# A change to a kernel

A Trainium2 kernel in Tile. Each change is traced through the code before it is run; then its result is given, and at the end why.

## The inputs

From the reference program:

~~~python
D_MODEL = 2048
BATCH = 1
SEQ = 256
DEPTH = 2
N_A_LAYERS = DEPTH // 2
N_B_LAYERS = DEPTH - N_A_LAYERS
RMS_EPS = 1e-6
E_A = D_MODEL
POOL_WINDOWS = (2, 4, 8, 16)
N_POOL_GROUPS = len(POOL_WINDOWS)
POOL_GROUP_DIM = E_A // N_POOL_GROUPS
HEAD_DIM = 128
HEADS_PER_GROUP = D_MODEL // HEAD_DIM
DILATED_PAIRS = ((128, 1), (512, 4), (2048, 16))
N_DIL_GROUPS = len(DILATED_PAIRS)
E_B = HEADS_PER_GROUP * HEAD_DIM
ROPE_THETA = 10000.0
NEG_INF = -1e30
N_A_LAYERS_2 = DEPTH // 2
N_B_LAYERS_2 = DEPTH - N_A_LAYERS_2
GM_WIDTH = 2 * D_MODEL
GM_GROUPS = 16
GM_GROUP_DIM = GM_WIDTH // GM_GROUPS
CHUNK = 128
N_HEADS = 16
QK_NOPE_DIM = 128
QK_ROPE_DIM = 64
V_HEAD_DIM = 128
Q_LORA_RANK = 512
KV_LORA_RANK = 512
ATTN_WIDTH = N_HEADS * V_HEAD_DIM
Q_BLOCK = 128
EPS = 1e-6
_drawn_inputs = setup_inputs
def setup_inputs(seed=0):
    out = dict(first_inputs(seed))
    for name, value in second_inputs(seed + 1).items():
        if name != "x":
            out[name + "_2"] = value
    return out
def setup_inputs(seed=0):
    import zlib
    import numpy as np
    out = dict(_drawn_inputs(seed))
    spreads = {}
    factors = {'norm_kv': 3.822,
     'norm_b': 3.725,
     'ada_b_2': 3.884,
     'norm_g_2': 8.0,
     'a_ln_g_2': 8.0,
     'a_ln_b_2': 8.0,
     'a_b_s_2': 3.958,
     'kv_ada_b_2': 8.0,
     'kv_norm_g_2': 8.0,
     'kv_g_kva_2': 23.758,
     'kv_g_kn_2': 24.285,
     'kv_g_kr_2': 27.996,
     'b_g_qa_2': 8.0,
     'b_g_qn_2': 26.569,
     'b_g_qr_2': 30.241}
    for name, (base, spread) in spreads.items():
        noise = np.random.default_rng([zlib.crc32(name.encode()), seed]).standard_normal(out[name].shape)
        drawn = base * np.exp(spread * noise) if base else spread * noise
        out[name] = __import__('jax').numpy.asarray(drawn.astype(out[name].dtype))
    for name, factor in factors.items():
        out[name] = (out[name] * factor).astype(out[name].dtype)
    return out
~~~

## The kernel

This version passes the check below. Parts that the changes do not touch are left out, as marked.

~~~python
import math
from contextlib import ExitStack
import numpy as np
import concourse.bass as bass
import concourse.tile as tile
from concourse import mybir
from concourse._compat import with_exitstack
F32 = mybir.dt.float32
F32R = mybir.dt.float32r
AF = mybir.ActivationFunctionType
OP = mybir.AluOpType
AX = mybir.AxisListType
PSUM = bass.MemoryType.PSUM
P = 128
D = 2048
S = 256
T = 2
NB = 512
KT = D // P
EPS = 1e-6
# ... lines 21 to 23 left out
CK = 2
LAG = 2
AHEAD = 4
FETCH = 3
_VEC = [
# ... lines 29 to 40 left out
def tile_kernel(ctx: ExitStack, tc: tile.TileContext, A: dict, out: bass.AP):
    ctx.enter_context(tc.manual_schedule())
    nc = tc.nc
    act, dve, pe, pool, sp = nc.scalar, nc.vector, nc.tensor, nc.gpsimd, nc.sync
    const = ctx.enter_context(tc.tile_pool(name="const", bufs=1))
    big = ctx.enter_context(tc.tile_pool(name="big", bufs=6))
    wp = ctx.enter_context(tc.tile_pool(name="wp", bufs=5))
# ... lines 48 to 53 left out
    sc_p = scx.enter_context(tc.tile_pool(name="sc", bufs=1, space=PSUM))
    dram = ctx.enter_context(tc.tile_pool(name="dram", bufs=1, space=bass.MemoryType.DRAM))
# ... lines 56 to 62 left out
    def B16(dt, name):
        return big.tile([P, 16, 256], dt, tag="b16", name=name)
    def T2(name, dt=F32):
        return t2.tile([P, NB], dt, tag="t2", name=name)
    def ST(name):
        return st.tile([P, 16], F32, tag="st", name=name)
# ... lines 69 to 75 left out
    def nm(s):
        uid[0] += 1
        return f"{s}_{uid[0]}"
    PLAN = []
    def plan(W, n0, K=KT, nn=NB, wk0=0, first=(), k0=0):
        k, i = k0, 0
        while k < K:
            n = first[i] if i < len(first) else min(CK, K - k)
            kk = (wk0 + k) % CK
            PLAN.append((W[n0 // nn, (wk0 + k) // CK, :, kk:kk + n, :], n, nn))
            k += n
            i += 1
    def spans(cuts):
        return list(zip((0, *cuts), (*cuts, KT)))
    def plan_pair(W0, n0, W1, n1, *cuts):
        for ka, kb in spans(cuts):
            plan(W0, n0, kb, k0=ka)
            plan(W1, n1, kb, k0=ka)
    w_in_a, w_grp_a, w_out_a = A["w_in_a"], A["w_grp_a"], A["w_out_a"]
    w_in_b, w_out_b = A["w_in_b"], A["w_out_b"]
    a_w_in, a_w_out = A["a_w_in_2"], A["a_w_out_2"]
    b_w_in, w_uq, w_ukv, w_out2 = A["b_w_in_2"], A["b_w_uq_2"], A["kv_w_ukv_2"], A["b_w_out_2"]
    GW = 2 * D
    plan(w_in_a, 0, first=(1, 1))
    NFIRST = len(PLAN)
    plan(w_in_a, NB)
    for g in range(4):
        plan(w_in_a, D + g * NB)
        plan(w_grp_a, g * NB, K=4)
        if g + 2 < 4:
            plan(w_in_a, (g + 2) * NB)
    for j in range(4):
        plan(w_out_a, j * NB)
    for W in (A["w_k"], A["w_v"]):
        for hq in range(4):
            plan(W, hq * NB)
    L1 = [(0, 0), (1, 0), (2, 0), (3, 0), (0, 1), (1, 1), (2, 1), (3, 1), (0, 2), (1, 2), (2, 2),
          (0, 3), (1, 3), (2, 3), (3, 3), (3, 2)]
    for g, hq in L1:
        plan(w_in_b, g * D + hq * NB)
# ... lines 116 to 123 stand in the diff
            plan(a_w_in, (4 * half + jj) * NB)
        for jj in range(4):
# ... lines 126 to 134 stand in the diff
        if kind == "z":
            plan(b_w_in, NB + hq * NB)
        for b in range(2 if kind != "z" else 0):
            if kind == "q":
                plan(w_uq, (2 * hq + b) * 384, K=4, nn=384)
            else:
                plan(w_ukv, (2 * hq + b) * NB, K=4)
    plan_pair(w_out2, 0, w_out2, NB, 8, 12)
    plan(w_out2, 2 * NB)
    plan(w_out2, 3 * NB)
    vec = const.tile([P, NVEC], F32, name="vec")
    sp.dma_start(vec, A["vecT"])
    xT = B16(F32, "xT")
# ... lines 148 to 152 left out
    ident = const.tile([P, P], F32, name="ident")
    mhalf = const.tile([P, 16], F32, name="mhalf")
    dve.memset(mhalf, -0.5)
    def rstd(ssq, w, n, name):
        ms = ST(nm(name + "_ms"))
        dve.tensor_scalar(ms[:, :w], ssq, 1.0 / n, EPS, op0=OP.mult, op1=OP.add)
        r = ST(nm(name + "_r"))
        pool.tensor_tensor(r[:, :w], ms[:, :w], mhalf[:, :w], op=OP.pow)
        return r
    clk = {"s": 0, "c": 0, "dma": 0, "hi": 0, "ahead": AHEAD, "rate": 0.0, "due": 0.0, "head": 0, "ada": 0}
    tasks = {}
    raws, parts = {}, {}
    def after(d, fn):
        tasks.setdefault(clk["s"] + d, []).append(fn)
    trq, headq, slow = [], [], []
    ready = set()
    def when(d, keys, fn):
        def go():
# ... lines 171 to 175 left out
    def through(d, name, fill, use):
        def go():
            pt = trp(nm(name))
            fill(pt)
            after(1, lambda: use(pt))
        if d:
            after(d, lambda: trq.append(go))
        else:
            trq.append(go)
    def after_each(d, *fns):
        for i, fn in enumerate(fns):
            after(d + i, fn)
    def fetch(c):
        src, nk, nn = PLAN[c]
# ... lines 190 to 192 left out
        w = wp.tile([P, CK * NB], F32, tag="wraw", name=nm("wraw"), bufs=5)
# ... lines 194 to 216 left out
    def begin():
# ... lines 218 to 220 left out
        lows = []
# ... lines 222 to 250 left out
    def mm3(p, hH, hL, k, t, wh, wl, j, nn, start, stop):
        ts = slice(t * P, (t + 1) * P)
# ... lines 253 to 255 left out
    class Stream:
        def __init__(self, names, H, L, K, order, nn=NB, lag=0):
            self.H, self.L, self.K, self.order, self.nn, self.lag = H, L, K, order, nn, lag
            self.ws = []
            self.names, self.ps = names, [None] * len(names)
        def __len__(self):
            return len(self.order) + self.lag
        def step(self, i):
            n = len(self.order)
            begin()
            if i < n:
                self.ws.append(take())
            todo = [(i, j, t) for j in range(CK) for t in range(T)] if not self.lag else \
                   [(i, j, 0) for j in range(CK)] + [(i - self.lag, j, 1) for j in range(CK)]
            for ii, j, t in todo:
                if 0 <= ii < n and j < self.order[ii][2]:
                    b, k0, _ = self.order[ii]
                    if self.ps[b] is None:
                        self.ps[b] = [acc(nm(self.names[b])) for _ in range(T)]
                    mm3(self.ps[b][t], self.H, self.L, k0 + j, t, *self.ws[ii], j, self.nn,
                        k0 + j == 0, k0 + j == self.K - 1)
            end()
    def chunks(K, first=()):
        o, k = [], 0
        while k < K:
            n = first[len(o)] if len(o) < len(first) else min(CK, K - k)
            o.append((0, k, n))
            k += n
        return o
    def proj(hH, hL, K, name, nn=NB, first=()):
        s = Stream([name], hH, hL, K, chunks(K, first), nn)
        for i in range(len(s)):
            s.step(i)
        return s.ps[0]
    def pair_order(*cuts):
        return [(b, k, CK) for ka, kb in spans(cuts) for b in (0, 1) for k in range(ka, kb, CK)]
    def proj2(names, H, L, cuts, done):
        s = Stream(names, H, L, KT, pair_order(*cuts))
        last = max(i for i, o in enumerate(s.order) if o[0] == 0)
# ... lines 295 to 299 left out
    def split_to(H, L, src):
        act.activation(H, src, AF.Copy)
        dve.tensor_sub(L, src, H.bitcast(F32))
    def transpose_block(src, name):
        pt = trp(nm(name))
        for j in range(4):
            pe.transpose(pt[:, j, :], src[:, j * P:(j + 1) * P], ident)
        return pt
    def tr_then(d, src, name, fn):
        def fill(pt):
            for j in range(4):
                pe.transpose(pt[:, j, :], src[:, j * P:(j + 1) * P], ident)
        through(d, name, fill, fn)
    def bcast_rows(ap, n):
        return bass.AP(tensor=ap.tensor, offset=ap.offset, ap=[[0, P], [1, n]])
    sc = const.tile([P, D], F32, tag="silu_c", name="silu_c")
    ada = {}
    def ada_init():
        sp.dma_start(sc, bcast_rows(A["c_2"][0], D))
        after(2, lambda: act.activation(sc, sc, AF.Silu))
    adaw = (A["ada_w0"], A["ada_w1"])
    gates = []
# ... lines 322 to 333 stand in the diff
        ada[key] = d
        bias = V(key + "_b")
        def part(j, half):
            clk["ada"] += 1
            if phase["name"] == "room" and clk["ada"] % 3:
                w = phase["pool"].tile([P, CK * NB], F32, tag="araw", name=nm("araw"))
            else:
                w = wp.tile([P, CK * NB], F32, tag="wraw", name=nm("araw"), bufs=5)
            sp.dma_start(w, W[n0 // P + j, half])
            def mul():
                dve.tensor_tensor_reduce(out=w, in0=w, in1=sc[:, half * 1024:(half + 1) * 1024], scale=1.0,
                                         scalar=d[:, j:j + 1] if half else bias[:, j:j + 1],
                                         op0=OP.mult, op1=OP.add, accum_out=d[:, j:j + 1])
# ... lines 347 to 363 stand in the diff
    open_phase("room", 2)
    hH, hL = B16(F32R, "haH"), B16(F32R, "haL")
    xk = [slice(k, k + n) for _, k, n in chunks(KT, (1, 1))]
    band = PC("band")[:, :1536].rearrange("p (g t) -> p g t", g=4)
    xn = big.tile([P, T, D], F32, tag="b16", name="x_nat")
    for c in range(5):
        fetch(c)
    clk["dma"] = 5
    ssq = ST("ssq_x")
    inv = ST("inv_a")
    def x_load(t):
        sp.dma_start(xn[:, t, :], A["x"][0, t * P:(t + 1) * P, :])
    def x_stat(t, j0):
        for j in (j0, j0 + 1):
            act.activation(T2(nm("junk")), xn[:, t, j * NB:(j + 1) * NB], AF.Square,
                           accum_out=ssq[:, 4 * t + j:4 * t + j + 1])
# ... lines 380 to 395 left out
    def u_evac(g, ps, d):
# ... lines 397 to 400 left out
        def copy():
            for t in range(T):
                u = T2(nm("u"))
                act.activation(u, ps[t], AF.Copy, scale=inv[:, t:t + 1])
                us.append(u)
# ... lines 406 to 422 left out
    def gate_grp(g):
        sb = T2(nm("scale_b"))
        sp.dma_start(sb, bcast_rows(A["scale_a"][0, g * NB:(g + 1) * NB], NB))
        ps = proj(hH, hL, KT, f"ga{g}")
# ... lines 427 to 430 left out
        def scale():
# ... lines 432 to 439 left out
        for t in range(T):
            ts = slice(t * P, (t + 1) * P)
# ... lines 442 to 456 left out
    kvH, kvL = B16(F32R, "kvH"), B16(F32R, "kvL")
    bH, bL = B16(F32R, "hbH"), B16(F32R, "hbL")
    ssq1 = ST("ssq_x1")
    def oa_block(j):
        js = slice(j * NB, (j + 1) * NB)
        ks = slice(4 * j, 4 * j + 4)
# ... lines 463 to 467 left out
        ps = proj(yH, yL, KT, f"oa{j}")
        def add():
            for t in range(T):
                dve.tensor_add(xbs[t], ps[t], xbs[t])
# ... lines 472 to 477 left out
        def norms(t, pt):
            ts = slice(t * P, (t + 1) * P)
            tmps = []
            for gname, H in (("norm_kv", kvH), ("norm_b", bH)):
                tmp = T2(nm("hx")).rearrange("p (a b) -> p a b", a=4)
# ... lines 483 to 485 left out
            def lows():
                for tmp, H, L in zip(tmps, (kvH, bH), (kvL, bL)):
                    dve.tensor_sub(L[:, ks, ts], tmp, H[:, ks, ts].bitcast(F32))
# ... lines 489 to 513 left out
    def rope_block(ps, name, key, dst):
        for t in range(T):
            def go(t=t):
                a = rope_evac(ps[t], t, rope, name)
                def out(pt):
                    act.activation(dst(t), pt, AF.Copy)
                    ready.add((key, t))
# ... lines 521 to 524 left out
    vv = big.tile([P, T, D], F32, tag="b16", name="v1")
# ... lines 526 to 530 left out
        ps = proj(kvH, kvL, KT, f"v{hq}")
        def v_evac(ps=ps, hq=hq):
# ... lines 533 to 536 left out
    mH, mL = B16(F32R, "mgH"), B16(F32R, "mgL")
    qTs, sgs, os_ = {}, {}, {}
    def merge(hq):
# ... lines 540 to 542 left out
        for t in range(T):
            ts = slice(t * P, (t + 1) * P)
            tr_then(1 + t, o[t], "mgtr", lambda pt, ts=ts: split_to(mH[:, 4 * hq:4 * hq + 4, ts], mL[:, 4 * hq:4 * hq + 4, ts], pt))
    def head1(d, hq, hh):
        h = 4 * hq + hh
        hs = slice(hh * P, (hh + 1) * P)
        scale = 1.0 / math.sqrt(P)
        qT = qTs[hq]
        sm, ps = [None] * T, [None] * T
# ... lines 552 to 555 left out
            ps[t] = sc_p.tile([P, 1024], F32, tag="sc", name=nm("a1sc"))
# ... lines 557 to 567 left out
        def expo(t):
            n = 3 * P * (t + 1)
            act.activation(sm[t][:, :n], sm[t][:, :n], AF.Exp, scale=scale, bias=s[0][:, 2 + t:3 + t],
                           accum_out=s[0][:, 4 + t:5 + t])
        def add(t):
            nk = P * (t + 1)
            e = sm[t][:, :nk]
            for g in range(1, 3):
                dve.tensor_add(e, e, sm[t][:, g * nk:(g + 1) * nk])
            if t == 1:
                dve.reciprocal(s[0][:, 6:8], s[0][:, 4:6])
# ... lines 579 to 592 left out
        def norm(po):
            if hq in sgs:
# ... lines 595 to 598 left out
                def fill(pt):
                    for t in range(T):
                        pe.transpose(pt[:, t, :], m[:, t, :], ident)
# ... lines 602 to 623 left out
    for g, hq in L1:
# ... lines 625 to 635 left out
        else:
            ps = proj(bH, bL, KT, f"q{g}_{hq}")
            q = t4.tile([P, 4, 256], F32, tag="t4", name=nm("qT"))
            qTs.setdefault(hq, []).append(q)
            rope_block(ps, "qr", ("q", g, hq), lambda t, q=q: q[:, :, t * P:(t + 1) * P])
            if g == 2:
                for hh, d in enumerate(HEADS[hq]):
                    head1(d, hq, hh)
                clk["rate"] = (0.22, 0.22, 0.0, 0.3)[hq]
    def gmod(key, gname):
        g = ada[key]
        dve.scalar_tensor_tensor(g, ada[key], 1.0, V(gname), op0=OP.add, op1=OP.mult)
        return g
# ... lines 649 to 705 stand in the diff
    class Ob:
        def __init__(self, j, d):
            self.j, self.js = j, slice(j * NB, (j + 1) * NB)
            self.xf = {}
            after(d, self.load) if d else self.load()
        def load(self):
            self.gf = T2(nm("gf"))
            sp.dma_start(self.gf, bcast_rows(A["norm_f"][self.js], NB))
            self.xb = [T2(nm("xb")) for _ in range(T)]
            for t in range(T):
                sp.dma_start(self.xb[t], x1d[t * P:(t + 1) * P, self.js])
        def evac(self, p, t):
            j, xb = self.j, self.xb[t]
            dve.tensor_add(xb, p, xb)
            act.activation(p, xb, AF.Square, accum_out=ssq2[t][:, j:j + 1])
            xf = self.xf[t] = T2(nm("xf"))
# ... lines 722 to 745 stand in the diff
        gm0.append(gmod("sc0", "norm_g0"))
    after(12, ob_gmod)
    after(11, lambda: obs.append(Ob(0, 0)))
    after(14, lambda: obs.append(Ob(1, 0)))
    proj2(["ob0", "ob1"], mH, mL, (8, 12), lambda b, ps: obs[b].whole(ps))
    open_phase("room", 2)
# ... lines 752 to 774 stand in the diff
        sp.dma_start(wsT, A["wsT"])
    def tri_ws():
        pool.affine_select(wsT, wsT, pattern=[[0, 16], [1, P]], compare_op=OP.is_ge, fill=0.0, base=0,
# ... lines 778 to 784 stand in the diff
        for t in range(T):
            dve.bn_aggr(ln[:, 2 * t:2 * t + 2], bst[t].rearrange("p a b -> p (a b)"))
        for t in range(T):
            dve.tensor_scalar(lnv[:, t:t + 1], ln[:, 2 * t + 1:2 * t + 2], EPS, None, op0=OP.add)
        pool.tensor_tensor(lnr[:, :T], lnv[:, :T], mhalf[:, :T], op=OP.pow)
    after(3, ln_stats)
    b_s = V("b_s")
    def ln_block(j, d):
        js = slice(j * NB, (j + 1) * NB)
        lg, lb = T2(nm("lng")), T2(nm("lnb"))
        def load():
            sp.dma_start(lg, bcast_rows(A["a_ln_g_2"][0, js], NB))
            sp.dma_start(lb, bcast_rows(A["a_ln_b_2"][0, js], NB))
# ... lines 798 to 803 left out
    def mix_block(j, ps):
        js = slice(j * NB, (j + 1) * NB)
        us = []
        def gelu():
            for t in range(T):
                u = T2(nm("gu"))
                act.activation(u, ps[t], AF.Gelu_apprx_tanh)
                us.append(u)
        def mix(t, pt):
            pm = pt.rearrange("p a b -> p (a b)")
            for g in range(2):
                gs = slice(g * 256, (g + 1) * 256)
                pe.matmul(pm[:, gs], wsT[:, 2 * j + g, :], vg[t][:, js][:, gs], start=True, stop=True)
        def mul(t, pt):
            v, pm = vg[t][:, js], pt.rearrange("p a b -> p (a b)")
            for g in range(2):
                gs = slice(g * 256, (g + 1) * 256)
                dve.scalar_tensor_tensor(v[:, gs], pm[:, gs], b_s[:, 2 * j + g:2 * j + g + 1], us[t][:, gs],
                                         op0=OP.add, op1=OP.mult)
# ... lines 823 to 834 stand in the diff
                act.activation(ps[t], ps[t], AF.Square, accum_out=s[:, t:t + 1])
                cs.append(c)
        def scale():
            for t in range(T):
                act.activation(cs[t], cs[t], AF.Copy, scale=r[0][:, t:t + 1])
        def gain(t, pt):
            ts = slice(t * P, (t + 1) * P)
            tmp = T2(nm("hx")).rearrange("p (a b) -> p a b", a=4)
            dve.tensor_mul(tmp, pt, V(gname).unsqueeze(2).to_broadcast([P, 4, P]))
            split_to(H[:, :, ts], L[:, :, ts], tmp)
        def tr():
            for t in range(T):
                tr_then(0, cs[t], name + "tr", lambda pt, t=t: gain(t, pt))
        after_each(1, copy, lambda: r.append(rstd(s[:, :T], T, 512, name)), scale, lambda: None, tr)
        return H, L
    def z_evac(hq, ps):
        def silu():
            zs[hq] = [T2(nm("sz")) for _ in range(T)]
            for t in range(T):
                act.activation(zs[hq][t], ps[t], AF.Silu)
            ready.add(("z", hq))
        after(1, silu)
    zs = {}
    ssq4 = [ST(f"ssq_x4{t}") for t in range(T)]
    x4d = dram.tile([S, D], F32, name="x4d")
    x5d = dram.tile([S, D], F32, name="x5d")
    class Go:
        def __init__(self, half, j, d):
            self.half, self.j, self.js = half, j, slice(j * NB, (j + 1) * NB)
            after(d, self.load)
        def load(self):
            self.gt = T2(nm("gate"))
            sp.dma_start(self.gt, bcast_rows(gates[0][0, self.js], NB))
            self.xb = [T2(nm("xb")) for _ in range(T)]
            for t in range(T):
                sp.dma_start(self.xb[t], (x4d if self.half else x3d)[t * P:(t + 1) * P, self.js])
        def evac(self, p, t):
            xb, yb = self.xb[t], T2(nm("yb"))
            dve.tensor_mul(yb, p, self.gt)
            if self.half == 0:
                dve.scalar_tensor_tensor(xb, xb, inv1[t][:, 0:1], yb, op0=OP.mult, op1=OP.add)
            else:
# ... lines 877 to 898 stand in the diff
        z = [T2(nm("gz")) for _ in range(T)]
        def silu():
            for t in range(T):
                act.activation(z[t], ps[t], AF.Silu)
        def mul():
            for t in range(T):
                dve.tensor_mul(z[t], z[t], vg[t][:, js])
        after_each(1, silu, mul)
        for t in range(T):
            ts = slice(t * P, (t + 1) * P)
            tr_then(4 + t, z[t], "gytr", lambda pt, ts=ts: split_to(gH[:, 4 * jj:4 * jj + 4, ts], gL[:, 4 * jj:4 * jj + 4, ts], pt))
    ln_block(0, 4)
    gms = []
    for half in range(2):
        clk["rate"] = 0.5
        for jj in range(4):
# ... lines 915 to 917 left out
            mix_block(j, proj(hH, hL, KT, f"gu{j}"))
        gH, gL = B16(F32R, f"gyH{half}"), B16(F32R, f"gyL{half}")
        clk["rate"] = 0.75
        for jj in range(4):
            gz_evac(4 * half + jj, proj(hH, hL, KT, f"gz{4 * half + jj}"), gH, gL)
        clk["rate"] = 0.4
        if half == 0:
            for j in range(4):
                go = Go(0, j, 4)
                if j == 3:
                    ln_block(4, 4)
# ... lines 929 to 934 stand in the diff
    after(8, go_gmod)
    for j in range(3):
# ... lines 937 to 947 stand in the diff
        if spare:
            return spare.pop(0)
        return t4.tile([P, 4, 256], dt, tag="t4", name=nm(name))
    pc = PC("pc2")
    rope2 = pc[:, 0:256].rearrange("p (t c d) -> p t c d", t=T, c=2)
    gr = pc[:, 256:384].rearrange("p (i d) -> p i d", i=2)
    rt = pc[:, 384:896].rearrange("p (i t c d) -> p i t c d", i=2, t=T, c=2)
    mc0, mc1 = pc[:, 896:1024], pc[:, 1024:1280]
    krT = pc[0:64, 1280:1536]
    def consts_2():
        sp.dma_start(mc0, A["cmask0"])
        sp.dma_start(mc1, A["cmask1"])
        sp.dma_start(rope2, A["rope2"])
        sp.dma_start(gr[:, 0, :], bcast_rows(A["kv_g_kr_2"], 64))
        sp.dma_start(gr[:, 1, :], bcast_rows(A["b_g_qr_2"][0], 64))
    def rope_gain():
        for i in range(2):
            for t in range(T):
# ... lines 966 to 988 stand in the diff
    wh = wl = None
    for k0 in (0, KT // 2):
        begin()
        if k0 == 0:
            wh, wl = take()
        for k in range(k0, k0 + KT // 2):
            pe.matmul(pk[:64, :256], wh[:, k, :], kvH[:, k, :], start=k == 0, stop=False)
            pe.matmul(pk[:64, :256], wl[:, k, :], kvH[:, k, :], start=False, stop=False)
            pe.matmul(pk[:64, :256], wh[:, k, :], kvL[:, k, :], start=False, stop=k == KT - 1)
# ... lines 998 to 1016 left out
    def kr_rope():
        for t in range(T):
            k, r = kr["k"][t], kr["r"][:, t:t + 1]
            dve.scalar_tensor_tensor(k[:, 128:192], k[:, 0:64], r, rt[:, 0, t, 0, :], op0=OP.mult, op1=OP.mult)
            dve.scalar_tensor_tensor(k[:, 192:224], k[:, 32:64], r, rt[:, 0, t, 1, 0:32], op0=OP.mult, op1=OP.mult)
            dve.scalar_tensor_tensor(k[:, 224:256], k[:, 0:32], r, rt[:, 0, t, 1, 32:64], op0=OP.mult, op1=OP.mult)
            dve.tensor_add(k[:, 128:192], k[:, 128:192], k[:, 192:256])
        through(2, "krtr", kr_tr2, kr_out)
    def kr_tr2(pt):
        for t in range(T):
            pe.transpose(pt[:64, t, :], kr["k"][t][:, 128:192], ident)
    def kr_out(pt):
        act.activation(krT.rearrange("p (t n) -> p t n", t=T), pt[:64, :T, :], AF.Copy)
# ... lines 1030 to 1035 stand in the diff
        qs = [phase["pool"].tile([P, 4, 192], F32, tag="t3", name=nm("q2")) for _ in range(T)]
        s = ST(nm("q2s"))
        rr, ns, as_ = [], [], []
        def part(b, ps):
            def copy():
                for t in range(T):
                    p2 = ps[t][:, :384].rearrange("p (h d) -> p h d", h=2)
                    act.activation(qs[t][:, 2 * b:2 * b + 2, :], p2, AF.Copy)
                    jk = T2(nm("junk"))[:, :384].rearrange("p (h d) -> p h d", h=2)
                    act.activation(jk, p2, AF.Square)
                    dve.tensor_reduce(s[:, 4 * t + 2 * b:4 * t + 2 * b + 2], jk[:, :, :P], axis=AX.X, op=OP.add)
                    dve.tensor_reduce(s[:, 8 + 4 * t + 2 * b:8 + 4 * t + 2 * b + 2], jk[:, :, P:], axis=AX.X, op=OP.add)
            after(1, copy)
# ... lines 1049 to 1071 left out
            def out(pt):
                act.activation(qs_[hq][0][:, :, t * P:(t + 1) * P], pt, AF.Copy, scale=V("g_qn"))
                ready.add(("qn", hq, t))
            tr_then(0, ns[t], "q2tr", out)
        def rtr(t):
            def fill(pr):
                for h in range(4):
                    pe.transpose(pr[:64, h, :], as_[t][:, h * 64:(h + 1) * 64], ident)
            def out(pr):
                act.activation(qs_[hq][1][:, :, t * P:(t + 1) * P], pr[:64], AF.Copy)
                ready.add(("qr", hq, t))
# ... lines 1083 to 1087 left out
    vv = big.tile([P, T, D], F32, tag="b16", name="v2")
    kT = B16(F32, "kT2")
    def ukv_pair(hq):
        kn = [T2(nm("kn")) for _ in range(T)]
        ks = ST(nm("kss"))
        def part(b, ps):
# ... lines 1094 to 1119 left out
            def out(pt, t=t):
                act.activation(kT[:, 4 * hq:4 * hq + 4, t * P:(t + 1) * P], pt, AF.Copy, scale=V("g_kn"))
                ready.add(("kn", hq, t))
# ... lines 1123 to 1127 left out
    def head2(d, hq, hh):
        h = 4 * hq + hh
        hs = slice(hh * P, (hh + 1) * P)
        scale = 192.0 ** -0.5
        x = {}
        def score():
            psc = x["psc"] = sd_p.tile([P, 4, P], F32, tag="sd", name=nm("a3sc")).rearrange("p a b -> p (a b)")
            qnT, qrT = qs_[hq]
            for t in range(T):
                ts = slice(t * P, (t + 1) * P)
# ... lines 1138 to 1140 left out
        def top():
            sm, s = x["sm"], x["s"] = T2(nm("a3sm")), ST(nm("a3s"))
            for t in range(T):
                nk = P * (t + 1)
                dve.tensor_tensor_reduce(out=sm[:, t * P:t * P + nk], in0=x["psc"][:, t * P:t * P + nk], in1=(mc0, mc1)[t],
                                         scale=1.0, scalar=-3e38, op0=OP.add, op1=OP.max, accum_out=s[:, t:t + 1])
# ... lines 1147 to 1168 left out
        def norm():
# ... lines 1170 to 1174 left out
            if count[hq] == 4:
                for t in range(T):
                    ts = slice(t * P, (t + 1) * P)
# ... lines 1178 to 1193 left out
    class O2:
        def __init__(self, j, d):
            self.js = slice(j * NB, (j + 1) * NB)
            after(d, self.load)
# ... lines 1198 to 1203 left out
        def evac(self, p, t):
            xb, yb = self.xb[t], T2(nm("yb"))
            dve.tensor_mul(yb, p, self.gt)
            dve.tensor_add(xb, xb, yb)
            sp.dma_start(out[0, t * P:(t + 1) * P, self.js], xb)
        def whole(self, ps):
            for t in range(T):
                after(1 + t, lambda t=t: self.evac(ps[t], t))
# ... lines 1212 to 1258 left out
def _layout(inp):
    col = lambda v: v.reshape(-1, P).T
    ab, kb = inp["ada_b_2"], inp["kv_ada_b_2"]
    vecs = {
        "norm_a": inp["norm_a"][0], "norm_kv": inp["norm_kv"], "norm_b": inp["norm_b"][0],
        "norm_g0": inp["norm_g_2"][0], "norm_g1": inp["norm_g_2"][1], "kv_norm_g": inp["kv_norm_g_2"],
        "sh0_b": ab[0, :D], "sc0_b": ab[0, D:2 * D], "sh1_b": ab[1, :D], "sc1_b": ab[1, D:2 * D],
        "ga0_b": ab[0, 2 * D:], "ga1_b": ab[1, 2 * D:], "kvsh_b": kb[:D], "kvsc_b": kb[D:],
        "g_kva": inp["kv_g_kva_2"], "g_qa": inp["b_g_qa_2"][0],
        "g_kn": inp["kv_g_kn_2"], "g_qn": inp["b_g_qn_2"][0],
    }
    cols = [inp["a_b_s_2"][0].T if n == "b_s" else col(vecs[n]) for n, _ in _VEC]
    return {
        "vecT": np.ascontiguousarray(np.concatenate(cols, 1)),
        "xT": np.ascontiguousarray(inp["x"][0].T.reshape(KT, P, S).transpose(1, 0, 2)),
        "ada_w0": _ada_tiles(inp["ada_w_2"][0]), "ada_w1": _ada_tiles(inp["ada_w_2"][1]),
        "kv_ada_w": _ada_tiles(inp["kv_ada_w_2"]),
# ... lines 1276 to 1281 stand in the diff
_WEIGHTS = ["w_in_a", "w_grp_a", "w_out_a", "w_k", "w_v", "w_in_b", "w_out_b", "a_w_in_2", "a_w_out_2",
            "kv_w_ukv_2", "b_w_in_2", "b_w_out_2"]
def _tiles(w, nn=NB):
    k, n = w.shape
# ... lines 1286 to 1291 stand in the diff
    aps = {k: nc.dram_tensor("in_" + k, a.shape, mybir.dt.from_np(a.dtype), kind="ExternalInput").ap()
           for k, a in arrays.items()}
    out = nc.dram_tensor("out_0", (1, S, D), F32, kind="ExternalOutput").ap()
    with tile.TileContext(nc) as tc:
        tile_kernel(tc, aps, out)
    return nc
def arrays_of(inputs):
    inp = {k: np.asarray(v) for k, v in inputs.items()}
    arrays = {k: np.ascontiguousarray(inp[k]) for k in _DIRECT}
    for k in _WEIGHTS:
        w = inp[k][0] if k.endswith(("_a", "_b")) or k[:2] in ("a_", "b_") else inp[k]
        arrays[k] = np.concatenate([_tiles(m) for m in w]) if w.ndim == 3 else _tiles(w)
# ... lines 1304 to 1312 left out
~~~

## The check

Each version is built for the chip and then run in the instruction-level simulator with its race detector on. The run must end, and the outputs must be finite and agree with the reference within bounds. A version can fail by a data race, a semaphore race, a deadlock, NaN or inf, wrong values, a read of memory that it has not written, or a refusal by the build. The simulator fills memory that was never written with NaN and refuses most reads of bytes that still belong to an earlier tile. Tile gives a tile its slot at its first write; tiles of one tag take their slots in the order in which the code first writes them, while other ready work may be reordered; a deadlock over slots is found when the kernel is built.

## Change 1, to the kernel above

~~~diff
--- before.py
+++ after.py
@@ -116,8 +116,7 @@
     plan_pair(w_out_b, 0, w_out_b, NB, 8, 12)
     plan(w_out_b, 2 * NB)
     plan(w_out_b, 3 * NB)
-    plan_pair(a_w_in, GW, a_w_in, GW + NB, 8)
-    for j in range(2, 8):
+    for j in range(8):
         plan(a_w_in, GW + j * NB)
     for half in range(2):
         for jj in range(4):
@@ -126,9 +125,10 @@
             plan(a_w_in, 2 * GW + (4 * half + jj) * NB)
         for j in range(4):
             plan(a_w_out, j * NB, wk0=half * KT)
-    plan_pair(b_w_in, 0, b_w_in, NB, 8)
+    plan(b_w_in, 0)
     plan(A["w_dkv"], 0)
     PLAN.append((A["w_dkr"], KT, 64))
+    plan(b_w_in, NB)
     L3 = ["q0", "k0", "k1", "k2", "q1", "k3", "q2", "z1", "q3", "z2", "z3"]
     for kind, hq in L3:
         hq = int(hq)
@@ -322,12 +322,14 @@
     for i in range(2):
         gd = dram.tile([1, D], F32, name=f"gate{i}")
         gates.append(gd)
-    def store_row(src, dst, name):
+    shd = [dram.tile([1, D], F32, name=f"shift{i}") for i in range(2)]
+    shWd = [dram.tile([1, NB], F32, name=f"shiftW{i}") for i in range(2)]
+    def store_row(src, dst, name, n=16):
         def cp(pt):
             row = T2(nm(name))
-            dve.tensor_copy(row[:16, :P], pt[:16, 0, :])
-            after(1, lambda: sp.dma_start(dst[0].rearrange("(k p) -> k p", p=P), row[:16, :P]))
-        through(3, name, lambda pt: pe.transpose(pt[:16, 0, :], src, ident), cp)
+            dve.tensor_copy(row[:n, :P], pt[:n, 0, :])
+            after(1, lambda: sp.dma_start(dst[0].rearrange("(k p) -> k p", p=P), row[:n, :P]))
+        through(3, name, lambda pt: pe.transpose(pt[:n, 0, :], src, ident), cp)
     done = set()
     def ada_vec(key, W, n0):
         d = const.tile([P, 16], F32, name="ada_" + key)
@@ -347,17 +349,42 @@
                 if (j, half) == (15, 1):
                     if key[:2] == "ga":
                         store_row(d, gates[int(key[2])], "gate_row")
+                    elif key in ("sh0", "sh1"):
+                        store_row(d, shd[int(key[2])], "shift_row")
                     done.add(key)
             slow.append((clk["s"] + 2, mul))
         for j in range(16):
             for half in range(2):
                 part(j, half)
                 yield
+    def ada_shift(i, W):
+        d = ST(f"sh_dot{i}")
+        def part(q, jp, row):
+            clk["ada"] += 1
+            w = wp.tile([P, CK * NB], F32, tag="wraw", name=nm("sraw"), bufs=5).rearrange("p (j n) -> p j n", j=2)
+            sp.dma_start(w, W[q, jp])
+            def mul():
+                for jj in range(2):
+                    a = d[:, 2 * jp + jj:2 * jp + jj + 1]
+                    dve.tensor_tensor_reduce(out=w[:, jj], in0=w[:, jj], in1=row, scale=1.0, scalar=a if q else 0.0,
+                                             op0=OP.mult, op1=OP.add, accum_out=a)
+                if (q, jp) == (3, 1):
+                    store_row(d[:, :4], shWd[i], "shW_row", 4)
+                    done.add(f"shW{i}")
+            slow.append((clk["s"] + 2, mul))
+        for q in range(4):
+            row = T2(nm("sh_row"))
+            sp.dma_start(row, bcast_rows(shd[i][0, q * NB:(q + 1) * NB], NB))
+            for jp in range(2):
+                part(q, jp, row)
+                yield
     def ada_all():
         for key, W, n0 in (("sh0", adaw[0], 0), ("sc0", adaw[0], D), ("ga0", adaw[0], 2 * D),
                            ("kvsh", A["kv_ada_w"], 0), ("kvsc", A["kv_ada_w"], D),
                            ("sh1", adaw[1], 0), ("sc1", adaw[1], D), ("ga1", adaw[1], 2 * D)):
             yield from ada_vec(key, W, n0)
+            if key[:2] == "sc":
+                yield from ada_shift(int(key[2]), A["sh_w" + key[2]])
     ada_gen = ada_all()
     def need(*keys):
         assert done.issuperset(keys), (keys, done)
@@ -649,57 +676,38 @@
     def cols_mul(z, pt, g, j, t):
         ks = slice(4 * j, 4 * j + 4)
         dve.tensor_mul(z[:, ks, t * P:(t + 1) * P], pt, g[:, ks].unsqueeze(2).to_broadcast([P, 4, P]))
-    def row_bcast(r, pb):
-        pe.matmul(pb, r[:, 0:1].to_broadcast([P, P]), ident, start=True, stop=True)
-        return pb
-    def mod_split(z, rbs, sh, H, L, ts, k0, k1):
-        w = len(ts) * P
-        t0 = ts[0] * P
-        n = 4 // len(ts)
-        for ka in range(k0, k1, n):
-            tmp = T2(nm("hx")).rearrange("p (a b) -> p a b", a=n)
-            for i, t in enumerate(ts):
-                dve.tensor_mul(tmp[:, :, i * P:(i + 1) * P], z[:, ka:ka + n, t * P:(t + 1) * P],
-                               rbs[t].unsqueeze(1).to_broadcast([P, n, P]))
-            for i in range(n):
-                k = ka + i
-                act.activation(H[:, k, t0:t0 + w], tmp[:, i, :], AF.Identity, bias=sh[:, k:k + 1])
-            for i in range(n):
-                k = ka + i
-                dve.scalar_tensor_tensor(L[:, k, t0:t0 + w], tmp[:, i, :], sh[:, k:k + 1],
-                                         H[:, k, t0:t0 + w].bitcast(F32), op0=OP.add, op1=OP.subtract)
-    def crossing(s0, s1, z, sh, evac, evac_tr, stats, fin, then=lambda i, rbs: None):
-        n0, n1 = len(s0.order), len(s1.order)
-        rbs = []
-        pb = sc_p.tile([P, 1024], F32, tag="sc", name=nm("inv_row"))
-        pieces = {1: ((0,), 4, 8), 2: ((1,), 0, 4), 3: ((1,), 4, 8),
-                  5: ((0, 1), 8, 10), 6: ((0, 1), 10, 12), 7: ((0, 1), 12, 14), 8: ((0, 1), 14, 16)}
-        clk["ahead"] = LAG
-        for i in range(len(s0)):
-            if i == n0:
-                evac(s0.ps[0][0], 0)
-            if i == n0 + 1:
-                rbs.append(stats(0, pb[:, 0:P]))
-                evac_tr(0)
-            s0.step(i)
-        evac(s0.ps[0][1], 1)
-        mod_split(z, rbs, sh, s1.H, s1.L, (0,), 0, 4)
-        rbs.append(stats(1, pb[:, NB:NB + P]))
-        evac_tr(1)
-        for i in range(n1 // 2 + 1):
-            if i in pieces:
-                mod_split(z, rbs, sh, s1.H, s1.L, *pieces[i])
-            s1.step(i)
-        last = max(i for i, o in enumerate(s1.order) if o[0] == 0)
-        for i in range(n1 // 2 + 1, len(s1)):
-            then(i - n1 // 2 - 1, rbs)
-            s1.step(i)
-            if i == last + s1.lag:
-                fin(0, s1.ps[0])
-        fin(1, s1.ps[1])
-        clk["ahead"] = AHEAD
+    def raw_split(z, H, L, j, t):
+        ks, ts = slice(4 * j, 4 * j + 4), slice(t * P, (t + 1) * P)
+        split_to(H[:, ks, ts], L[:, ks, ts], z[:, ks, ts])
+    class Mod:
+        def __init__(self, r):
+            self.r = r
+            self.rb = T2(nm("rb"))[:, :S]
+            through(1, "rbc", self.fill, self.copy)
+        def fill(self, pt):
+            for t in range(T):
+                pe.matmul(pt[:, t, :], self.r[t].to_broadcast([P, P]), ident, start=True, stop=True)
+        def copy(self, pt):
+            act.activation(self.rb, pt[:, :T, :].rearrange("p a b -> p (a b)"), AF.Copy)
+        def split(self, z, sh, H, L, k):
+            tmp = T2(nm("hx")).rearrange("p (a b) -> p a b", a=2)
+            dve.tensor_mul(tmp, z[:, k:k + 2, :], self.rb.unsqueeze(1).to_broadcast([P, 2, S]))
+            for i in range(2):
+                act.activation(H[:, k + i, :], tmp[:, i, :], AF.Identity, bias=sh[:, k + i:k + i + 1])
+            def lows():
+                for i in range(2):
+                    dve.scalar_tensor_tensor(L[:, k + i, :], tmp[:, i, :], sh[:, k + i:k + i + 1],
+                                             H[:, k + i, :].bitcast(F32), op0=OP.add, op1=OP.subtract)
+            after(1, lows)
+        def all(self, d, every, z, sh, H, L):
+            for i in range(8):
+                after(d + int(i * every), lambda i=i: self.split(z, sh, H, L, 2 * i))
+    def shifted(ps, r, row):
+        for t in range(T):
+            dve.scalar_tensor_tensor(ps[t], ps[t], r[t], row, op0=OP.mult, op1=OP.add)
     x3d = dram.tile([S, D], F32, name="x3d")
     z3 = B16(F32, "z3")
+    rH, rL = B16(F32R, "x3H"), B16(F32R, "x3L")
     ssq2, ssq3 = [ST(f"ssq_x2{t}") for t in range(T)], [ST(f"ssq_x3{t}") for t in range(T)]
     inv1 = []
     gm0 = []
@@ -722,24 +730,29 @@
             dve.tensor_mul(xf, xb, self.gf)
             act.activation(p, xf, AF.Square, accum_out=ssq3[t][:, j:j + 1])
             after(3, lambda: sp.dma_start(x3d[t * P:(t + 1) * P, self.js], xf))
-        def evac_tr(self, t):
-            cols_mul(z3, transpose_block(self.xf[t], "x3tr"), gm0[0], self.j, t)
         def whole(self, ps):
+            def out(t, pt):
+                cols_mul(z3, pt, gm0[0], self.j, t)
+                raw_split(z3, rH, rL, self.j, t)
             def go():
                 for t in range(T):
                     self.evac(ps[t], t)
                 for t in range(T):
-                    tr_then(2 + t, self.xf[t], "x3tr", lambda pt, t=t: cols_mul(z3, pt, gm0[0], self.j, t))
+                    tr_then(1 + t, self.xf[t], "x3tr", lambda pt, t=t: out(t, pt))
             after(1, go)
-    def stats_f(t, pb):
-        s = ST(nm("s23"))
-        dve.tensor_reduce(s[:, 0:1], ssq2[t][:, :4], axis=AX.X, op=OP.add)
-        dve.tensor_scalar(s[:, 2:3], s[:, 0:1], EPS / D, EPS * EPS, op0=OP.mult, op1=OP.add)
-        dve.tensor_reduce(s[:, 1:2], ssq3[t][:, :4], axis=AX.X, op=OP.add)
-        dve.scalar_tensor_tensor(s[:, 2:3], s[:, 1:2], 1.0 / D, s[:, 2:3], op0=OP.mult, op1=OP.add)
-        pool.tensor_tensor(s[:, 3:4], s[:, 2:3], mhalf[:, 0:1], op=OP.pow)
-        inv1.append(rstd(s[:, 0:1], 1, D, "inv_f"))
-        return row_bcast(s[:, 3:4], pb)
+    def stats_f():
+        r = []
+        for t in range(T):
+            s = ST(nm("s23"))
+            dve.tensor_reduce(s[:, 0:1], ssq2[t][:, :4], axis=AX.X, op=OP.add)
+            dve.tensor_scalar(s[:, 2:3], s[:, 0:1], EPS / D, EPS * EPS, op0=OP.mult, op1=OP.add)
+            dve.tensor_reduce(s[:, 1:2], ssq3[t][:, :4], axis=AX.X, op=OP.add)
+            dve.scalar_tensor_tensor(s[:, 2:3], s[:, 1:2], 1.0 / D, s[:, 2:3], op0=OP.mult, op1=OP.add)
+            r3 = ST(nm("r3"))[:, :1]
+            pool.tensor_tensor(r3, s[:, 2:3], mhalf[:, 0:1], op=OP.pow)
+            r.append(r3)
+            inv1.append(rstd(s[:, 0:1], 1, D, "inv_f"))
+        return r
     obs = []
     def ob_gmod():
         need("sh0", "sc0")
@@ -752,23 +765,36 @@
     clk["rate"] = 0.3
     ob = Ob(2, 4)
     ob.whole(proj(mH, mL, KT, "ob2"))
-    clk["rate"] = 0.0
-    ob = Ob(3, 6)
+    ob = Ob(3, 4)
+    ob.whole(proj(mH, mL, KT, "ob3"))
     hH, hL = B16(F32R, "hgH"), B16(F32R, "hgL")
-    vg = [big.tile([P, GW], F32, tag="b16", name=f"vg{t}") for t in range(T)]
+    vg = []
     bst = [const.tile([P, 8, 6], F32, name=f"bst{t}") for t in range(T)]
-    def gv_evac(j, ps):
+    def gv_evac(j, ps, d=1):
         js = slice(j * NB, (j + 1) * NB)
         def gelu():
+            if not vg:
+                vg.extend(big.tile([P, GW], F32, tag="b16", name=f"vg{t}") for t in range(T))
             for t in range(T):
                 act.activation(vg[t][:, js], ps[t], AF.Gelu_apprx_tanh)
         def bn():
             for t in range(T):
                 dve.bn_stats(bst[t][:, j, :], vg[t][:, js])
-        after_each(1, gelu, bn)
-    crossing(Stream(["ob3"], mH, mL, KT, chunks(KT), lag=LAG),
-             Stream(["gv0", "gv1"], hH, hL, KT, pair_order(8), lag=LAG),
-             z3, ada["sh0"], lambda p, t: ob.evac(p, t), ob.evac_tr, stats_f, gv_evac)
+        after_each(d, gelu, bn)
+    def row_load(i, to):
+        need(f"shW{i}")
+        row = T2(nm("shW"))
+        sp.dma_start(row, bcast_rows(shWd[i][0], NB))
+        to.append(row)
+    def norm_f():
+        mod0.append(Mod(stats_f()))
+        mod0[0].all(4, 1.4, z3, ada["sh0"], hH, hL)
+    mod0, row0 = [], []
+    after(2, norm_f)
+    after(5, lambda: row_load(0, row0))
+    ps = proj(rH, rL, KT, "gv0")
+    after(1, lambda: shifted(ps, mod0[0].r, row0[0]))
+    gv_evac(0, ps, 2)
     clk["rate"] = 0.78
     wsT = PC("wsT")[:, :D].rearrange("p (g t) -> p g t", g=16)
     def load_ws():
@@ -778,7 +804,7 @@
                            channel_multiplier=-1)
     after(4, load_ws)
     after(8, tri_ws)
-    for j in range(2, 8):
+    for j in range(1, 8):
         gv_evac(j, proj(hH, hL, KT, f"gv{j}"))
     ln, lnr, lnv = ST("ln"), ST("lnr"), ST("lnv")
     def ln_stats():
@@ -823,12 +849,13 @@
         after(1, gelu)
         for t in range(T):
             through(2 + t, "mix", lambda pt, t=t: mix(t, pt), lambda pt, t=t: mul(t, pt))
-    def lora_norm(ps, gname, name, fast=False):
+    def lora_norm(ps, gname, name, pre=lambda: None):
         H = t4_more(name + "H")
         L = t4_more(name + "L")
         s = ST(nm(name + "s"))
         cs, r = [], []
         def copy():
+            pre()
             for t in range(T):
                 c = T2(nm(name))
                 act.activation(c, ps[t], AF.Copy)
@@ -877,22 +904,25 @@
                 dve.tensor_add(xb, xb, yb)
                 act.activation(p, xb, AF.Square, accum_out=ssq4[t][:, self.j:self.j + 1])
             after(3, lambda: sp.dma_start((x5d if self.half else x4d)[t * P:(t + 1) * P, self.js], xb))
-        def evac_tr(self, t):
-            pt = transpose_block(self.xb[t], "x4tr")
-            cols_mul(z1, pt, gms[1], self.j, t)
-            cols_mul(zk, pt, gms[0], self.j, t)
         def whole(self, ps):
             def cols(t, pt):
+                cols_mul(z1, pt, gms[1], self.j, t)
+                raw_split(z1, rH, rL, self.j, t)
                 cols_mul(zk, pt, gms[0], self.j, t)
-                cols_mul(z1, pt, gms[1], self.j, t)
             for t in range(T):
                 after(1, lambda t=t: self.evac(ps[t], t))
                 if self.half:
-                    tr_then(3 + t, self.xb[t], "x4tr", lambda pt, t=t: cols(t, pt))
-    def stats_4(t, pb):
-        s = ST(nm("s4"))
-        dve.tensor_reduce(s[:, 0:1], ssq4[t][:, :4], axis=AX.X, op=OP.add)
-        return row_bcast(rstd(s[:, 0:1], 1, D, "inv_4"), pb)
+                    tr_then(2 + t, self.xb[t], "x4tr", lambda pt, t=t: cols(t, pt))
+    def stats_4():
+        r = []
+        for t in range(T):
+            s = ST(nm("s4"))
+            dve.tensor_reduce(s[:, 0:1], ssq4[t][:, :4], axis=AX.X, op=OP.add)
+            dve.tensor_scalar(s[:, 1:2], s[:, 0:1], 1.0 / D, EPS, op0=OP.mult, op1=OP.add)
+            r4 = ST(nm("r4"))[:, :1]
+            pool.tensor_tensor(r4, s[:, 1:2], mhalf[:, 0:1], op=OP.pow)
+            r.append(r4)
+        return r
     def gz_evac(j, ps, gH, gL):
         js = slice(j * NB, (j + 1) * NB)
         jj = j % 4
@@ -929,6 +959,7 @@
                 go.whole(proj(gH, gL, KT, f"go0{j}"))
             need("ga0")
     zk, z1 = B16(F32, "zk"), B16(F32, "z1")
+    rH, rL = B16(F32R, "x5H"), B16(F32R, "x5L")
     def go_gmod():
         need("kvsh", "kvsc", "sh1", "sc1")
         gms.extend((gmod("kvsc", "kv_norm_g"), gmod("sc1", "norm_g1")))
@@ -937,11 +968,12 @@
         go = Go(1, j, 4)
         go.whole(proj(gH, gL, KT, f"go1{j}"))
     go = Go(1, 3, 4)
+    go.whole(proj(gH, gL, KT, "go13"))
     clk["rate"] = 0.0
     for _ in ada_gen:
         assert False
+    kvH, kvL = B16(F32R, "kv2H"), B16(F32R, "kv2L")
     hH, hL = B16(F32R, "h2H"), B16(F32R, "h2L")
-    kvH, kvL = B16(F32R, "kv2H"), B16(F32R, "kv2L")
     more = const.tile([P, 2, 4, 256], F32R, tag="silu_c", name="more")
     spare = [more[:, 0], more[:, 1]]
     def t4_more(name, dt=F32R):
@@ -966,23 +998,20 @@
                 dve.tensor_mul(rt[:, i, t, 0, :], rope2[:, t, 0, :], gr[:, i, :])
                 dve.tensor_mul(rt[:, i, t, 1, 0:32], rope2[:, t, 1, 0:32], gr[:, i, 32:64])
                 dve.tensor_mul(rt[:, i, t, 1, 32:64], rope2[:, t, 1, 32:64], gr[:, i, 0:32])
-    qc = []
-    def firsts(b, ps):
-        if b == 0:
-            qc.extend(lora_norm(ps, "g_qa", "cq"))
-        else:
-            z_evac(0, ps)
-    def kv_mod(i, rbs):
-        if i in (0, 2, 4, 6):
-            mod_split(zk, rbs, ada["kvsh"], kvH, kvL, (0, 1), 2 * i, 2 * i + 4)
-    crossing(Stream(["go13"], gH, gL, KT, chunks(KT), lag=LAG),
-             Stream(["cq", "z0"], hH, hL, KT, pair_order(8), lag=LAG),
-             z1, ada["sh1"], lambda p, t: go.evac(p, t), go.evac_tr, stats_4, firsts, kv_mod)
     scx.close()
     open_phase("score", 3)
     sd_p = ctx.enter_context(tc.tile_pool(name="sd", bufs=2, space=PSUM))
-    after(2, consts_2)
-    after(5, rope_gain)
+    mod1, row1 = [], []
+    def norm_4():
+        mod1.append(Mod(stats_4()))
+        mod1[0].all(4, 1.4, zk, ada["kvsh"], kvH, kvL)
+        mod1[0].all(15, 1.4, z1, ada["sh1"], hH, hL)
+    after(2, norm_4)
+    after(5, lambda: row_load(1, row1))
+    after(10, consts_2)
+    after(14, rope_gain)
+    ps = proj(rH, rL, KT, "cq")
+    qc = lora_norm(ps, "g_qa", "cq", lambda: shifted(ps, mod1[0].r, row1[0]))
     dkv = proj(kvH, kvL, KT, "dkv")
     cH, cL = lora_norm(dkv, "g_kva", "ckv")
     pk = acc("dkr")
@@ -1030,6 +1059,7 @@
         ready.update((("kr", 0), ("kr", 1)))
     after(1, kr_copy)
     through(6, "krtr", kr_tr, kr_stat)
+    z_evac(0, proj(hH, hL, KT, "z0"))
     qs_ = {}
     qcH, qcL = qc
     def q_block(hq):
@@ -1276,6 +1306,8 @@
         "w_dkv": _tiles(inp["kv_w_dkv_2"][:, :NB]),
         "w_dkr": np.ascontiguousarray(inp["kv_w_dkv_2"][:, NB:].reshape(KT, P, 64).transpose(1, 0, 2)),
         "b_w_uq_2": _tiles(inp["b_w_uq_2"][0], 384),
+        "sh_w0": _shift_tiles(inp["a_w_in_2"][0][:, 2 * D:2 * D + NB]),
+        "sh_w1": _shift_tiles(inp["b_w_in_2"][0][:, :NB]),
         "wsT": np.ascontiguousarray(inp["a_w_s_2"][0].transpose(2, 0, 1)),
     }
 _DIRECT = ["x", "scale_a", "norm_f", "c_2", "a_ln_g_2", "a_ln_b_2", "kv_g_kr_2", "b_g_qr_2"]
@@ -1286,6 +1318,8 @@
     return np.ascontiguousarray(w.reshape(k // (CK * P), CK, P, n // nn, nn).transpose(3, 0, 2, 1, 4))
 def _ada_tiles(w):
     return np.ascontiguousarray(w.T.reshape(-1, P, 2, D // 2).transpose(0, 2, 1, 3))
+def _shift_tiles(w):
+    return np.ascontiguousarray(w.T.reshape(2, 2, P, 4, NB).transpose(3, 0, 2, 1, 4))
 def build(arrays):
     import concourse.bacc as bacc
     nc = bacc.Bacc("TRN2", target_bir_lowering=False, num_devices=1, dynamic_dma_scratch_size=1024)
~~~

### Trace

1. The diff in order.
 - PLAN: gv0/gv1 become single streams. The tail becomes cq, dkv, dkr, z0.
 - `store_row` gains `n`. New DRAM rows `shd`, `shWd`.
 - `ada_vec` stores sh0/sh1 rows. `ada_shift` adds 8 parts after each of sc0 and sc1 (tags wraw, t2, st).
 - `row_bcast`, `mod_split` and `crossing` go. `raw_split`, `Mod` and `shifted` come in. New b16 pair `rH, rL`.
 - `Ob.whole` also splits z3. `stats_f` returns [P,1] columns. ob3 becomes a plain proj.
 - `vg` is made lazily. gv0 runs on `rH, rL`; gv1 to gv7 run on `hH, hL`.
 - `lora_norm` gains `pre`. `Go.whole` and `stats_4` change likewise. go13 becomes a plain proj.
 - cq runs on `rH, rL`, dkv on `kvH, kvL`, z0 on `hH, hL` after dkr.
 - Host: `sh_w0`, `sh_w1`, `_shift_tiles`.

2. Weight order. PLAN now gives ob2, ob3, then gv0 to gv7, and the code projects in that order. The tail gives `plan(b_w_in, 0)`, w_dkv, w_dkr, `plan(b_w_in, NB)`. The code runs `proj(rH, rL, KT, "cq")`, dkv, the dkr loop with one `take()`, and z0. The two sequences agree.

3. Layout of the shift dot. `w.T.reshape(2, 2, P, 4, NB).transpose(3, 0, 2, 1, 4)` gives (q, jp, p, jj, n). `W[q, jp]` is [128,2,512], which matches `"p (j n) -> p j n"` with j=2. Output column 256·jp+128·jj+p lands in `d[p, 2*jp+jj]`. The store transposes `d[:, :4]` to 4 rows of 128, and 4·128 = 512 = NB. For q=0 the seed is 0.0, so no unwritten scalar is read. The layout is consistent.

4. Algebra. h = z·r + sh, so hW = r·(zW) + shW. `shifted` computes `ps*r[t] + row` with tokens on partitions and r as [P,1]. Only `ps[t]` is in PSUM and `row` is in SBUF; the Trainium skill's PSUM page allows a VectorE instruction one PSUM tensor input. In `Mod.fill`, r broadcast against `ident` gives r[n] on every row. The two start=True matmuls share a bank in different columns and neither accumulates later, and that page says a first matmul clears bits, not data. The values hold.

5. b16 slots, six of them. At ob3: mH, mL, z3, rH, rL are five; hH takes the sixth. hL takes a slot from mH/mL after ob3. By gv0's gelu the other of that pair and the rH/rL pair are free for vg0, vg1. In go1: gyH, gyL, z1, rH, rL, zk are six. kv2H/kv2L then take the gy slots after go13, and h2H/h2L follow once rH/rL are read by cq. No circular hold is visible there. The t2 and st slot counts are left out, so those totals cannot be formed.

6. Late binding. `rH, rL` are rebound only after half 0, long after the Ob callbacks have run. `ps` is not rebound between gv0 and its `shifted`, since gv1 is passed inline. `norm_4` is registered after `kvH` and `hH` take their new tiles. These names resolve correctly.

7. Are the modulated tiles written before they are read? The removed `crossing` placed `mod_split` explicitly ahead of the steps that read it; now only step counts do so. `begin`/`end` bodies are left out, so the most favourable reading is taken: `after(d)` set before a proj runs at the head of step d-1, ahead of that step's matmuls. It cannot run earlier than step 0 for d=1.

8. Case hH/hL for gv1. `after(2, norm_f)` runs at step 1. `all(4, 1.4, ...)` puts the splits at 5 + int(1.4i). For i = 0..7, int gives 0,1,2,4,5,7,8,9, so splits fall at 5,6,7,9,10,12,13,14. `lows` is `after(1)`: 6,7,8,10,11,13,14,15. gv0 is 16/2 = 8 steps, so gv1's step i is 8+i: 8..15. i=5 writes L at 13 and reads at 13; i=7 writes at 15 and reads at 15. It fits with no spare step.

9. Case kvH/kvL for dkv has the same numbers: cq is 8 steps and dkv reads at 8..15. It also just fits. A less favourable reading of `after` would already fail at step 8 or here.

10. Case h2H/h2L for z0. `all(15, 1.4, z1, ada["sh1"], hH, hL)` runs from step 1, so splits are at 16 + {0,1,2,4,5,7,8,9} = 16,17,18,20,21,23,24,25. `lows` run at 17,18,19,21,22,24,25,26.
 Steps before z0: cq 8, dkv 8, and dkr 2 (`for k0 in (0, KT // 2): begin()`). That is 18, so z0 reads chunk i at 18+i: 18..25.
 i=0: L at 17, read at 18. i=3: 21 and 21. i=5: L[:, 10:12] at 24, read at 23. i=6: 25 against 24. i=7: 26 against 25. The last three low pairs are issued after the matmuls that read them.

11. Can something close it? The offset grew by 11 (4 to 15) while the reading stream moved only 10 steps (8 to 18), and the first case had no slack. `mm3` receives `hL` in the same step, and PLAN holds no further entry between w_dkr and z0. Lines 998 to 1016 are left out; an extra step there would close it, but no printed line shows one. Tile orders a read after writes already issued, so a read issued first gets no dependency on the later write. `hL` has its slot from its first chunk, with columns 10 to 15 still holding an earlier b16 tile's bytes.

12. Other places. `row_load` asserts `shW0` at step 4 of gv0; the total of parts rises by 16 with the printed rates stretched over ob3, gv0, gv1 and go13. Whether it suffices depends on unseen pacing lines. `done.add` precedes the `shWd` store by several steps; for shW1, 32 ga1 parts follow, which leaves room.

13. Weighing. The step count of z0 against the splits from `all(15, 1.4, ...)` gives a read ahead of its write even on the most favourable reading, independent of engine speed. The forecast is a read in z0 of low-part bytes of `h2L` not yet written for that tile. The ada pacing asserts are only possible faults and rank below it.

Verdict before the run: it reads memory that it has not written, or goes out of bounds (chance of passing: 24 in 100).

### Result

The version read memory that it had not written, or went out of bounds.

~~~text
RuntimeError: Attempt to read data for sbuf tensor h2L_13970 (id: 2475) accessed memory that's potentially conflicting with
  - x5L_13218 (line 64, id: 2346)
~~~

## Trying a fix

Step 10 already found this: `h2L` is the `hL` that z0 reads, with its last three low pairs issued late. `x5L` is the earlier `rL`, read by cq, whose old bytes those reads meet. The id numbers only label these tensors.

~~~diff
--- before.py
+++ after.py
@@ -1006,5 +1006,5 @@
         mod1.append(Mod(stats_4()))
         mod1[0].all(4, 1.4, zk, ada["kvsh"], kvH, kvL)
-        mod1[0].all(15, 1.4, z1, ada["sh1"], hH, hL)
+        mod1[0].all(14, 1.2, z1, ada["sh1"], hH, hL)
     after(2, norm_4)
     after(5, lambda: row_load(1, row1))
~~~

Registered at step 1, the splits now run at 15, 16, 17, 18, 19, 21, 22 and 23, and the lows one step later, ending at 24. z0 reads at 18 to 25, so every chunk has a spare step. The first `hH` write stays after cq, and no split shares a step with the kv splits ending at 14. Denser splits may press the unseen t2 count, and later values were never checked. Chance of passing: 77 in 100.

The patched version passed the check.

The pass confirms that starting the second set of splits earlier and closer together cures the late low parts; the patched version was not run on a chip. The step numbers rest on the left-out `begin` and `end` and on lines 998 to 1016. Nothing of the change is given up. Both `all(4, 1.4, ...)` calls keep fits without a spare step; they passed, but moving the reading stream up would break them.

## Why change 1 failed

The deciding rule is how Tile orders accesses: a read waits for the writes issued before it, so a matmul issued first is not made to wait for a later write. The message and the passing patch agree with this. Before the change, `crossing` protected these lines, because it called `mod_split` for each piece ahead of the step that read it. A chip (not run) would multiply stale bytes into z0 and give wrong values.

The trace in hindsight. The forecast was right, and by the real cause. Step 10 decided it, with step 11 supplying the arithmetic: offset 4 to 15 is 11, stream start 8 to 18 is 10.

Steps 7 to 10 rested on a guess about the left-out `begin` and `end`, and steps 10 and 11 on lines 998 to 1016 adding no step. The message naming `h2L`, rather than `hgL` or `kv2L`, agrees with the tight fits of steps 8 and 9 and settles that no unseen step saved z0. Step 5's slot order is borne out by the `x5L` name. The pacing doubt of step 12 is answered: the patched version leaves that pacing alone and passed.

To carry over. When explicit step offsets replace an interleaved producer, list the issue step of each piece's last write, low parts included, against the step of the matmul that reads it, for every reading stream through its last chunk.
